# A change to a kernel

A Trainium2 kernel in raw Bass. Each change is traced through the code before it is run; then its result is given, and at the end why.

## The inputs

From the reference program:

~~~python
D_MODEL = 2048
BATCH = 1
SEQ = 256
DEPTH = 2
N_MIXERS = 2
N_RET_LAYERS = (DEPTH + 1) // 2
N_MLA_LAYERS = DEPTH // 2
EPS = 1e-6
ROPE_BASE = 10000.0
BLOCK = 128
RET_HEADS = 8
RET_DK = D_MODEL // RET_HEADS
RET_DV = 2 * RET_DK
RET_WIDTH = RET_HEADS * RET_DV
RET_QK = RET_HEADS * RET_DK
RET_IN = 2 * RET_QK + 2 * RET_WIDTH
MLA_HEADS = 16
MLA_NOPE = 128
MLA_ROPE = 64
MLA_V = 128
MLA_Q_RANK = 512
MLA_KV_RANK = 512
MLA_WIDTH = MLA_HEADS * MLA_V
MLA_IN = MLA_Q_RANK + MLA_KV_RANK + MLA_ROPE + MLA_WIDTH
DEPTH_2 = 1
HEAD_DIM = 64
N_FOX_HEADS = 16
N_DIL_HEADS = 16
FOX_WIDTH = N_FOX_HEADS * HEAD_DIM
DIL_WIDTH = N_DIL_HEADS * HEAD_DIM
MIX_WIDTH = FOX_WIDTH + DIL_WIDTH
ROPE_THETA = 500000.0
ROPE_DIM = HEAD_DIM // 4
DILATED_PAIRS = ((128, 1), (512, 4), (2048, 16))
Q_BLOCK = 128
PEER_HEADS = 8
PEER_N_KEYS = 128
PEER_N_EXPERTS = PEER_N_KEYS * PEER_N_KEYS
PEER_KEY_DIM = 256
PEER_HALF = PEER_KEY_DIM // 2
PEER_TOPK = 16
PEER_TOKEN_BLOCK = 128
def setup_inputs(seed=0):
    out = dict(first_inputs(seed))
    for name, value in second_inputs(seed + 1).items():
        if name != "x":
            out[name + "_2"] = value
    return out
def setup_inputs(seed=0):
    import zlib
    import numpy as np
    out = dict(_drawn_inputs(seed))
    spreads = {}
    factors = {'ada_b': 3.973,
     'ret_gn_g': 4.089,
     'mla_q_norm_g': 8.0,
     'mla_kv_norm_g': 7.938,
     'fox_out_gain_2': 19.013,
     'dil_out_gain_2': 18.431,
     'ffn_norm_gain_2': 34.31,
     'final_norm_gain_2': 7.443}
    for name, (base, spread) in spreads.items():
        noise = np.random.default_rng([zlib.crc32(name.encode()), seed]).standard_normal(out[name].shape)
        drawn = base * np.exp(spread * noise) if base else spread * noise
        out[name] = jnp.asarray(drawn.astype(out[name].dtype))
    for name, factor in factors.items():
        out[name] = (out[name] * factor).astype(out[name].dtype)
    return out
~~~

## The kernel

This version passes the check below. Parts that the changes do not touch are left out, as marked.

~~~python
from contextlib import ExitStack
import numpy as np
import concourse.bass as bass
from concourse import mybir
from concourse.alu_op_type import AluOpType as ALU
F = mybir.dt.float32
FR = mybir.dt.float32r
I32 = mybir.dt.int32
U32 = mybir.dt.uint32
ACT = mybir.ActivationFunctionType
AX = mybir.AxisListType
D = 2048
# ... lines 13 to 17 left out
NS = 4
# ... lines 19 to 79 left out
    def at(self, key):
        return self.sem, self.step * self.place[key]
    def to(self, key):
        self.made += 1
        assert self.place[key] == self.made, (key, self.made)
        return self.sem, self.step
# ... lines 86 to 88 left out
    def to(self):
        self.n += 1
        return self.sem, 1
    def at(self):
        return self.sem, self.n
def flat(x):
    return x.rearrange("p a b -> p (a b)")
def build(nc, A, out):
    ctx = ExitStack()
    with ctx:
# ... lines 99 to 113 left out
        bank = [ps[:, i, :] for i in range(8)]
        def at(off, *shape, of=arena):
            n = int(np.prod(shape))
            (lo_, _), seg = next((k, v) for k, v in of.items() if k[0] <= off and off + n <= k[1])
            a = seg[:, off - lo_:off - lo_ + n]
            if len(shape) == 2:
                a = a.rearrange("p (a b) -> p a b", a=shape[0])
            if len(shape) == 3:
                a = a.rearrange("p (a b c) -> p a b c", a=shape[0], b=shape[1])
            return a
# ... lines 124 to 161 left out
        cosR, sinR = at(W + 2048, 256), at(W + 2304, 256)
        QK = at(W + 2560, 4, 256)
        T1, T2 = at(W + 3584, 2, 256), at(W + 4096, 2, 256)
        VV = at(W + 4608, 2, 512)
        SD = at(W + 5632, 384)
        SG = at(W + 6016, 4, 256)
        YN = at(W + 7040, 2, 512)
        RQ = [at(W + 3840 + 256 * i, 256) for i in range(4)]
        YT = at(YG, 32, 256)
        YS = (at(16 * KB, 32, 256, of=arena_r), at(W, 32, 256, of=arena_r))
        ROWA, ROWB = at(YG, 128), at(YG + 128, 128)
        PI, PF = at(W + 2560, 256), at(W + 2816, 256)
        XN = at(YG, 2, D)
        TT = [at(YG + 4096 + 512 * i, 512) for i in range(2)]
        OT = at(YG, 2, 512)
        SQJ = [at(YG + 1024 + 512 * i, 512) for i in range(2)]
        OT2 = at(YG + 4096, 2, 512)
        SQJ2 = [at(YG + 5120 + 512 * i, 512) for i in range(2)]
        SGM = at(YG, 16, 256)
        CT = (at(YG + 4096, 8, 256, of=arena_r), at(YG + 6144, 8, 256, of=arena_r))
        TC_ = [at(W + 512 * i, 512) for i in range(2)]
        QN = [at(W + 1024 * i, 4, 256) for i in range(2)]
        KN = [at(W + 2048 + 1024 * i, 4, 256) for i in range(2)]
        VM = [at(W + 4096 + 1024 * i, 2, 512) for i in range(2)]
        QR = [at(W + 6144 + 512 * i, 2, 256) for i in range(2)]
        CTOK = GBA.rearrange("p (t n) -> p t n", t=2)
        RAW = at(144 * KB, 512)
        RT = [at(144 * KB + 512 + 512 * i, 512) for i in range(2)]
        OS = (at(16 * KB, 16, 256, of=arena_r), at(32 * KB, 16, 256, of=arena_r))
        DM, DC, DS = GBA[:, 0:384], GBA[:, 384:640], GBA[:, 640:896]
        O = at(YG, 2, D)
        FV, DV = at(YG + 4096, 2, 1024), at(YG + 6144, 2, 1024)
        FQ, FK, DQ, DK = (at(W + i * 2048, 8, 256) for i in range(4))
        RAW2 = [at(152 * KB, 512), at(144 * KB + 1408, 512)]
        RT2 = [at(152 * KB + 512 + 512 * i, 512) for i in range(2)]
        LF, LA, LM = (at(YG + 6144 + 256 * i, 256) for i in range(3))
        LT = at(152 * KB + 1536, 2, 128)
        NOT16 = st[:, 14:15]
        CN, CONE = at(144 * KB + 896, 256), at(144 * KB + 1152, 256)
        GATE = (cosM, sinM, KR)
        QT = at(YG + 4096, 16, 256)
        SC = [at(YG + 2048 * t, D) for t in range(2)]
        KT = at(W + 4352, 16, 128)
        FFG = at(W + 6400, G1C)
        XNT, HNG = at(144 * KB, 8, 256), at(144 * KB + 1792, 2, G1C)
        def column(o):
            cell = [o]
            def take_(*shape, of=arena):
                a = at(cell[0], *shape, of=of)
                cell[0] += int(np.prod(shape))
                return a, cell[0]
            return take_
        scratch, kept, kept2 = column(W), column(192 * KB + K_DM), column(192 * KB + K_PM)
        CA, EQ = scratch(4, 256)[0], scratch(64, 16)[0]
        VAL, IDX, IDF = scratch(16, 16)[0], scratch(16, 16)[0], scratch(16, 16)[0]
        TV, TC = scratch(8, 16)[0], scratch(128)[0]
        WK = scratch(256)[0]
        II = [scratch(128)[0] for _ in range(2)]
        IF, scratch_end = zip(*[scratch(128) for _ in range(2)])
        assert scratch_end[1] <= W + 4352
        EI, GT, HD = ([kept2(*n)[0] for _ in range(2)] for n in ((128,), (8, 16), (128,)))
        EF = [kept(2, 128)[0] for _ in range(2)]
        CFT = [EF[0][:, t, :] for t in range(2)]
        GS = kept(8)[0]
        EFR = [kept(2, 128, of=arena_r)[0] for _ in range(2)]
        SECOND = [kept(128)[0] for _ in range(2)]
        STEPN = kept(130)[0]
        STEP, NEG, POS = STEPN[:, 0:128], STEPN[:, 128:129], STEPN[:, 129:130]
        LESS = kept(128, of=arena_r)[0]
        IDR, kept_end = kept(128, of=arena_r)
        assert kept_end <= LBO + 4 * 384, kept_end - LBO
        abuf = [at(HLS + G1C * i, G1C) for i in range(7)]
        bbuf = [at(W + G1C * i, G1C) for i in range(4)]
# ... lines 235 to 242 stand in the diff
        G16 = at(144 * KB + 1536, 128)
# ... lines 244 to 250 stand in the diff
        def row_buf(n):
            r, i = row_slot(n)
            return (abuf, bbuf, ubuf, ubuf)[r][i]
        def before_row(n):
            last = max((m for m in range(n) if row_slot(m)[1] == row_slot(n)[1]), default=-1)
            return max(last, 255) if n >= 256 + 4 else last
        DIL_ORDER = (0, 2, 4, 1, 3, 5)
        plan = []
        raws = [at(RAWS + i * 1024, 1024) for i in range(8)]
        parts = [(at(HLS + i * 2048, 1024, of=arena_r), at(HLS + i * 2048 + 1024, 1024, of=arena_r)) for i in range(4)]
        def rows(src, k0, nk, c, n):
            return src[k0:k0 + nk * 128, c:c + n].rearrange("(k p) n -> p k n", p=128)
        def unit(src, k0, c, n=512, nk=2):
            return lambda ap: [(ap[:, 0:nk * n].rearrange("p (k n) -> p k n", k=nk), rows(src, k0, nk, c, n))]
        ticks = []
        def addw(fns, n=1024):
            for fn in fns:
                plan.append(("w", n, fn, None))
                if ticks and sum(p[0] == "w" for p in plan) % 9 in (1, 3, 5, 7, 8):
                    plan.append(ticks.pop(0))
        def ada_entry(layer, g, u):
            return ("ada", 1024, unit(A["ada_w"][layer], u * 256, g * 512), (layer, g, u))
        def mod_entry(q, k):
            def f(ap):
                cols_ = A["ada_w"][0][k * 128:(k + 1) * 128, 0:2 * D].rearrange("p (s n) -> p s n", s=2)
                return [(ap.rearrange("p (s n) -> p s n", s=2), cols_[:, :, q * 512:(q + 1) * 512])]
            return ("mod", 1024, f, (q, k))
        def cols512(src, c, nu=8):
            addw([unit(src, u * 256, c) for u in range(nu)])
        ret_in, ret_out = A["ret_w_in"][0], A["ret_w_out"][0]
        mla_in, mla_out = A["mla_w_in"][0], A["mla_w_out"][0]
        uq, ukv = A["mla_w_uq"][0], A["mla_w_ukv"][0]
        w2, wo2, pq = A["w_in_2"][0], A["w_out_2"][0], A["peer_query_2"][0]
        def qk_unit(h, u):
            def f(ap):
                v = ap.rearrange("p (k n) -> p k n", k=2)
                return [(v[:, :, 0:256], rows(ret_in, u * 256, 2, h * 256, 256)),
                        (v[:, :, 256:512], rows(ret_in, u * 256, 2, 2048 + h * 256, 256))]
            return f
        def head_units(src, c, hw, o, n):
            def part(a):
                def f(ap):
                    v = ap[:, 0:8 * n].rearrange("p (k h n) -> p k h n", k=2, h=4)
                    return [(v[:, k], src[(2 * a + k) * 128:(2 * a + k + 1) * 128, c:c + 4 * hw].rearrange(
                        "p (h n) -> p h n", h=4)[:, :, o:o + n]) for k in range(2)]
                return f
            return [part(0), part(1)]
        def kr_unit(a):
            def f(ap):
                v = ap.rearrange("p (k n) -> p k n", k=8)
                return [(v[:, :, j * 64:(j + 1) * 64], rows(mla_in, a * 1024, 8, 1024, 64)) for j in range(2)]
            return f
        plan += [mod_entry(0, k) for k in range(16)]
        for q in range(4):
            us = (2 * q, 2 * q + 1)
            for i, w in enumerate([qk_unit(0, u) for u in us] + [unit(ret_in, u * 256, 4096) for u in us]):
                plan.append(("w", 1024, w, None))
                if q < 3:
                    plan += [mod_entry(q + 1, 4 * i + k) for k in range(4)]
        cols512(ret_in, 8192)
        for n in range(16):
            for u in range(8):
                ticks.append(ada_entry(0, 8 + n, u) if n < 4 else ada_entry(1, n - 4, u))
        for h in range(1, 8):
            addw([qk_unit(h, u) for u in range(8)])
            cols512(ret_in, 4096 + h * 512)
            cols512(ret_in, 8192 + h * 512)
        for n in range(4):
            cols512(ret_out, n * 512, 16)
        assert not ticks
        cols512(mla_in, 0)
        cols512(mla_in, 512)
        cols512(mla_in, 1088)
# ... lines 324 to 371 left out
        before = {}
# ... lines 373 to 385 left out
        d_block = [dma_sig(f"d_block{i}", range(256 // NS)) for i in range(NS)]
# ... lines 387 to 464 left out
        rows_used = sig("rows_used", range(512))
        pairs64 = range(64)
        hid_stored = sig("hid_stored", pairs64)
# ... lines 468 to 475 left out
        rows_copied = sig("rows_copied", fours)
        multiplied, picked = sig("multiplied", fours), sig("picked", fours)
        first_hot = sig("first_hot", fours)
        compared, less_read, second_hot = sig("compared", fours), sig("less_read", fours), sig("second_hot", fours)
        built, stored = sig("built", fours), sig("stored", fours)
        block_used = sig("block_used", range(255))
        dense_made = sig("dense_made", range(4))
        gain_made = sig("gain_made", [0])
        dense_added = sig("dense_added", range(4))
        last_sq, last_sum = sig("last_sq", range(2)), sig("last_sum", range(2))
        last_root, last_made = sig("last_root", range(2)), sig("last_made", range(2))
        SUMS = bank[5][:, 0:128]
        BOTH = [ps[:, b:b + 2, :].rearrange("p b (k h i) -> p (b k) h i", k=2, h=2) for b in (1, 6)]
        BANK_OF = {(x, p): 4 + p % 2 if x == "N0" else (6, 7, 0, 1)[p] if x == "C" else p for x, p in pairs}
        GATE_BANK, FOX_BANK = (4, 6, 4, 6), (0, 2, 4, 6, 0, 2)
        def bank_of_pair(x, p):
            return bank[BANK_OF[x, p]]
        def raw_of(w):
            i = entry_of[w]
            return raws[i % 8][:, 0:plan[i][1]]
        def hi_of(w):
            return parts[w % 4][0][:, 0:plan[entry_of[w]][1]]
        def lo_of(w):
            return parts[w % 4][1][:, 0:plan[entry_of[w]][1]]
        def bc2(a):
            return a.unsqueeze(1).broadcast_to([128, 2, 256])
        halves2 = ((0, 128), (128, 384))
        def mla_units(i):
            each = (0,) * 12 + (3, 3, 3, 3, 2, 2)
            return range(sum(each[:i]), sum(each[:i + 1]))
        def fox_units(i):
            each = (0,) * 9 + (1, 2, 1, 2, 1, 2, 1, 2, 1, 1, 1, 1)
            return range(sum(each[:i]), sum(each[:i + 1])) if 0 <= i < 21 else ()
        down_rows, up_rows, down_blocks, up_blocks = A["down_rows"], A["up_rows"], A["down_blocks"], A["up_blocks"]
        PICK_AT = [146 + 5 * q // 4 for q in range(32)] + [187 + 2 * q for q in range(32)]
        HOT_AT = [192 + 2 * q for q in range(29)] + [250, 252]
        def sync(sp):
            sp.dma_start(ROWA[0:16, :], A["c"].rearrange("a (n p) -> (a n) p", p=128)).then_inc(*d_first.to(0))
            sp.dma_start(IDN, A["table"][:, K_ID:K_ID + 128]).then_inc(*d_first.to(1))
            def small_tensors():
                sp.dma_start(cst[:, K_ONE:K_DM], A["table"][:, K_ONE:K_DM]).then_inc(*d_cst.to("all"))
                r0 = 16
                for x, (name, n) in enumerate((("norm_g", 32), ("attn_norm_gain_2", 16), ("ffn_norm_gain_2", 16),
                                               ("mla_q_norm_g", 4), ("mla_kv_norm_g", 4), ("fox_out_gain_2", 8),
                                               ("dil_out_gain_2", 8)), 1):
                    sp.dma_start(ROWA[r0:r0 + n, :], A[name].rearrange("a (n p) -> (a n) p", p=128)).then_inc(*d_rows.to(x))
                    r0 += n
                sp.dma_start(ROWB[0:96, :], A["ada_b"].rearrange("a (n p) -> (a n) p", p=128)).then_inc(*d_rows.to(8))
                sp.dma_start(ROWB[96:128, :], A["ret_gn_g"].rearrange("a (n p) -> (a n) p", p=128)).then_inc(*d_rows.to(9))
            for i, (kind, n, fn, info) in enumerate(plan):
                if i == 6:
                    small_tensors()
                if i >= 8:
                    o = i - 8
                    if plan[o][0] == "mod":
                        sp.wait_ge(*(mod_t if plan[o][3][1] in TENSOR_K else ada_v).at(o))
                    elif plan[o][0] == "w":
                        sp.wait_ge(*lo_made.at(w_of[o]))
                    elif plan[o][0] == "ada":
                        sp.wait_ge(*ada_v.at(o))
                    else:
                        sp.wait_ge(*key_turned.at(2 * (o - key_entry) + 1))
                for dst, src in fn(raws[i % 8]):
                    sp.dma_start(dst, src).then_inc(wsem[i % 8], 16)
            for b in range(256):
                if b == 0:
                    sp.wait_ge(*hn_made.at(1))
                if b == 2:
                    sp.wait_ge(*sel_scored.at((1, 3)))
                if b >= NS:
                    sp.wait_ge(*block_used.at(b - NS))
                if b == 128:
                    sp.wait_ge(*block_used.at(127))
                if b == 130:
# ... lines 550 to 556 stand in the diff
            for t in range(2):
                sp.wait_ge(*last_made.at(t))
                sp.dma_start(out[0][t * 128:(t + 1) * 128, :], X[:, t, :]).then_inc(*d_out.to(t))
            sp.wait_ge(*d_out.at(1))
        def gpsimd(g):
            g.dma_start(X, A["x"][0].rearrange("(t p) d -> p t d", p=128)).then_inc(*d_x.to("all"))
            g.dma_start(PI.bitcast(I32), A["positions"][0].partition_broadcast(128)).then_inc(*d_pos.to("all"))
            g.dma_start(fb[0:16, 0:1], A["forget_bias_2"].rearrange("a n -> n a")).then_inc(*d_fb.to("all"))
            g.wait_ge(*gains.at(("N0", 1)))
            g.dma_start(flat(DTAB), A["decay"]).then_inc(*d_dec.to("all"))
            g.wait_ge(*rotated.at(("M", 3)))
            g.dma_start(GBA, A["final_norm_g"].partition_broadcast(128)).then_inc(*d_fg.to("all"))
            g.wait_ge(*fin_scaled.at((3, 1)))
            g.dma_start(GBA[:, 0:896], A["table"][:, K_DM:K_END]).then_inc(*d_tab.to("all"))
            g.wait_ge(*att_out.at(("L", 15)))
            g.dma_start(FFG, A["ffn_norm_gain_2"][0][D1:].partition_broadcast(128)).then_inc(*d_ff.to("all"))
            g.dma_start(STEPN, A["table"][:, K_STEP:K_ALL]).then_inc(*d_step.to("all"))
            g.wait_ge(*query_copied.at((3, 1)))
            for n in range(512):
                t, j = n // 128 % 2, n % 128
                if n < 256 and j % 64 == 0:
                    g.wait_ge(*chosen.at((t, j // 64)))
                if n == EARLY:
                    g.wait_ge(*gate_in.at(1))
                if n == RINGS[3][0] + 6:
                    g.wait_ge(*built.at((1, 31)))
                if before_row(n) >= 0:
                    g.wait_ge(*rows_used.at(before_row(n)))
                g.indirect_dma_start(
                    out=row_buf(n), out_offset=None, in_=down_rows if n < 256 else up_rows,
                    in_offset=bass.IndirectOffsetOnAxis(ap=EI[t][:, j:j + 1].bitcast(U32), axis=0)
                ).then_inc(*d_row[row_slot(n)[1]].to(n))
        def scalar(s):
            steps = Chain(sem("act_steps"))
            def cast(w):
                if w >= NW:
                    return
                s.wait_ge(*landed[entry_of[w]])
                if w >= 4:
                    s.wait_ge(*used_up.at(w - 4))
                s.copy(hi_of(w), raw_of(w)).then_inc(*hi_made.to(w))
            def turn(x, p, scale, bias, dst):
                T = TC_[p % 2] if x == "C" else flat(XNT[:, 2 * p:2 * p + 2, :]) if x == "E" and p < 4 else TT[p % 2]
                if p % 2:
                    s.wait_ge(*turned.at((x, p)))
                    if p >= 2:
                        s.wait_ge(*turn_lo.at((x, p - 2)))
                    for j in range(2):
                        k = 2 * p + j
                        o, i_, sc = T[:, j * 256:(j + 1) * 256], bank_of_pair(x, p)[:, j * 256:(j + 1) * 256], scale[:, k:k + 1]
                        if bias is None:
                            r = s.activation(o, i_, ACT.Copy, scale=sc)
                        else:
                            r = s.activation(o, i_, ACT.Identity, scale=sc, bias=bias[:, k:k + 1])
                    r.then_inc(*turn_a.to((x, p)))
                    s.wait_ge(*turn_a.at((x, p)))
                else:
                    s.wait_ge(*turn_v.at((x, p)))
                s.copy(flat(dst[0][:, 2 * p:2 * p + 2, :]), T).then_inc(*turn_hi.to((x, p)))
            def norm(x, col):
                s.activation(st[:, col:col + 2], st[:, col:col + 2], ACT.Sqrt, bias=epsc).then_inc(*root.to(x))
                s.wait_ge(*rstd.at(x))
                for n in range(4):
                    sl = slice(n * 512, (n + 1) * 512)
                    s.activation(XN[:, 1, sl], X[:, 1, sl], ACT.Copy, scale=st[:, col + 1:col + 2]).then_inc(*scaled_a.to((x, n)))
            def project_out(x, w0, units, done=0):
                for n in range(4):
                    for u in range(0 if n else done, units):
                        cast(w0 + n * units + u + 4)
                    for t in range(2):
                        junk = (SQJ2 if x == "O2" else SQJ)[t]
                        s.wait_ge(*out_added.at((x, n, t)))
                        if n:
# ... lines 630 to 637 left out
            def gate_copy(y, g):
                s.wait_ge(*gate_sum.at((y, g)))
                s.copy((GBA, GBB)[y][:, g * 512:(g + 1) * 512], bank[7]).then_inc(*gate_row.to((y, g)))
# ... lines 641 to 646 left out
            def flip_copy(x, i):
# ... lines 648 to 650 left out
                s.copy(PTB[i % 2], bank[6][:, 0:384]).then_inc(*flip_copied.to((x, i)))
# ... lines 652 to 670 left out
            def v_copy(h):
# ... lines 672 to 674 left out
                for t in range(2):
                    s.wait_ge(*(used_up if t else first_bank).at(w))
                    s.copy(VV[:, t, :], bank[2 + t]).then_inc(*v_copied.to((h, t)))
            def g_act(h):
# ... lines 679 to 681 left out
                for p in range(2):
                    s.wait_ge(*(used_up if p else first_bank).at(w))
                    s.activation(flat(SG[:, 2 * p:2 * p + 2, :]), bank[4 + p], ACT.Silu).then_inc(*g_silu.to((h, p)))
# ... lines 685 to 706 left out
            def ret_slab(i):
# ... lines 708 to 710 left out
                s.copy(flat(YS[0])[:, sl], flat(YT)[:, sl]).then_inc(*slab_hi.to(("Y", i)))
# ... lines 712 to 742 left out
            def silu_gate(g):
# ... lines 744 to 746 left out
                for p in range(2):
                    s.wait_ge(*(used_up if p else first_bank).at(w0 + 7))
                    s.activation(flat(SGM[:, 4 * g + 2 * p:4 * g + 2 * p + 2, :]), bank[GATE_BANK[g] + p],
# ... lines 750 to 757 left out
            s.copy(RAW[:, 0:256], bank[2][:, 0:256]).then_inc(*rot_copied.to("KR"))
            for g in range(1, 4):
                silu_gate(g)
            def lat_group(g):
# ... lines 762 to 764 left out
                for p in range(2):
                    s.wait_ge(*(used_up if p else first_bank).at(w0 + 1))
                    s.copy(flat(QN[a][:, 2 * p:2 * p + 2, :]), bank[p]).then_inc(*qn_copied.to((g, p)))
# ... lines 768 to 772 left out
                s.copy(RAW, bank[2]).then_inc(*rot_copied.to(("M", g)))
# ... lines 774 to 779 left out
                for t in range(2):
                    s.wait_ge(*(used_up if t else first_bank).at(w0 + 7))
                    s.copy(VM[a][:, t, :], bank[2 + t]).then_inc(*vm_copied.to((g, t)))
# ... lines 783 to 785 left out
            def slab(i):
                s.wait_ge(*att_out.at(("M", 4 * i + 3)))
                sl = slice(1024 * i, 1024 * i + 1024)
                s.copy(flat(OS[0])[:, sl], flat(SGM)[:, sl]).then_inc(*slab_hi.to(("S", i)))
# ... lines 790 to 815 left out
            for g in range(6):
# ... lines 817 to 819 left out
                for p in range(2):
                    s.wait_ge(*(used_up if p else first_bank).at(w0 + 7))
                    src = bank[FOX_BANK[g] + p]
                    if g < 4:
                        c = 4 * (g % 2) + 2 * p
                        d = flat((FQ if g < 2 else FK)[:, c:c + 2, :])
                        r = s.mul(d, src, 0.125) if g < 2 else s.copy(d, src)
                    else:
                        r = s.copy(FV[:, p, (g - 4) * 512:(g - 3) * 512], src)
# ... lines 829 to 834 left out
            def dil_groups():
                k = 0
                for j, g in enumerate(DIL_ORDER):
# ... lines 838 to 843 left out
                    for p in range(2):
                        s.wait_ge(*(used_up if p else first_bank).at(w0 + 7))
                        if g < 4:
                            if k >= 2:
                                s.wait_ge(*rotated.at(("D", k - 2)))
                            s.copy(RAW2[k % 2], bank[b0 + p]).then_inc(*rot_copied.to(("D", k)))
                            k += 1
                        else:
                            s.copy(DV[:, p, (g - 4) * 512:(g - 3) * 512], bank[b0 + p]).then_inc(*dv_copied.to((g - 4, p)))
# ... lines 853 to 862 left out
            for i in range(18):
                if i < 16:
                    exps("X", i)
                    next(work, None)
                if 0 <= i - 1 < 16:
                    flip_copy("X", i - 1)
            for i in range(22):
                if i < 16:
                    exps("L", i)
                if 0 <= i - 1 < 16:
                    flip_copy("L", i - 1)
                if i < 8:
                    next(work)
                if i == 1:
                    mix_part(0)
                if i in (8, 9):
                    for _ in work:
                        pass
                    turn("O", 2 * i - 16, colA[:, 88:104], None, HT)
                    turn("O", 2 * i - 15, colA[:, 88:104], None, HT)
                for u in fox_units(i - 1):
                    if u < 15:
                        cast(O3 + 4 + u)
                if i == 18:
                    mix_part(1)
            for p in range(4, 8):
                turn("O", p, colA[:, 88:104], None, HT)
                if p == 5:
                    cast(O3 + 4 + 15)
            for n in range(4):
                for u in range(4):
                    cast(O3 + 16 + 4 * n + u + 4)
                for t in range(2):
                    s.wait_ge(*out_added.at(("O3", n, t)))
                    if n:
                        s.wait_ge(*out_sq.at(("O3", n - 1, t)))
                    s.activation(SQJ[t], X[:, t, n * 512:(n + 1) * 512], ACT.Square, scale=float(D) ** -0.5,
                                 accum_out=SQ[:, t, n:n + 1]).then_inc(*out_sq.to(("O3", n, t)))
            s.wait_ge(*mean_sq.at("E"))
            norm("E", 20)
            for p in range(8):
                turn("E", p, colA[:, 64:80], None, HT)
            def sel_copy(t, g):
                s.wait_ge(*sel_scored.at((t, g)))
                s.wait_ge(*hn_made.at(1))
                s.copy(SC[t][:, g * 512:(g + 1) * 512], bank[4 + g]).then_inc(*sel_copied.to((t, g)))
            s.wait_ge(*turn_lo.at(("E", 7)))
            for g in range(4):
                for u in range(8):
                    cast(PQW + 8 * g + u + 4)
                    if g == 2 and u == 1:
                        sel_copy(0, 0)
                        sel_copy(0, 1)
                for p in range(2):
                    s.wait_ge(*(used_up if p else first_bank).at(PQW + 8 * g + 7))
                    c = 4 * g + 2 * p
                    s.copy(flat(QT[:, c:c + 2, :]), bank[2 * (g % 2) + p]).then_inc(*query_copied.to((g, p)))
            for t in range(2):
                for g in range(4):
                    if (t, g) not in ((0, 0), (0, 1)):
                        sel_copy(t, g)
            s.wait_ge(*d_step.at("all"))
            s.mul(LESS, STEP, -1.0)
            s.copy(IDR, IDN).then_inc(*rounded.to(0))
            def picks(t):
                s.wait_ge(*gate_in.at(t))
                s.activation(GT[t], GT[t], ACT.Exp).then_inc(*gate_exp.to(t))
                s.copy(flat(EFR[t]), flat(EF[t])).then_inc(*picks_rounded.to(t))
                s.wait_ge(*picks_turned.at(t))
                s.mul(SECOND[t], bank[t][:, 0:128], -1.0).then_inc(*turned_read.to(t))
            for q in pairs64:
                if q in (20, 40):
                    picks(q // 20 - 1)
# ... lines 936 to 945 stand in the diff
                if fours.index((t, q)) >= 2:
                    s.wait_ge(*rows_picked.at(fours[32 * t + q - 2]))
                if t:
                    r = s.activation(o, bank[2], ACT.Abs, bias=NEG)
                else:
                    r = s.activation(PH[q % 2], BOTH[q % 2][:, :, 1, :], ACT.Abs, bias=NEG)
                r.then_inc(*spread_read.to((t, q)))
                s.wait_ge(*spread_read.at((t, q)))
                s.activation(o, o, ACT.Relu, scale=-1.0, bias=1.0).then_inc(*pick_hot.to((t, q)))
            def rows_copy(t, q):
                s.wait_ge(*rows_picked.at((t, q)))
                if 32 * t + q >= 3:
                    s.wait_ge(*picked.at(fours[32 * t + q - 3]))
                s.copy(PR[(32 * t + q) % 3], bank[3 + q % 2]).then_inc(*rows_copied.to((t, q)))
            def store(t, q):
                s.wait_ge(*built.at((t, q)))
                s.copy(CO[t][:, :, 4 * q:4 * q + 4], bank[6 + q % 2].rearrange("p (t i) -> p i t", t=4)).then_inc(
                    *stored.to((t, q)))
            def gelu(t):
                s.wait_ge(*hid_all.at(t))
                s.activation(HD[t], HD[t], ACT.Gelu_apprx_tanh).then_inc(*gelud.to(t))
            def coefficients(t):
                s.wait_ge(*coef_turned.at(t))
                s.copy(CFT[t], bank[5 * t][:, 0:128]).then_inc(*coef_copied.to(t))
            def first_tile(q):
                o2 = OH2[0]
                if q < 32:
                    if q:
                        s.wait_ge(*built.at((0, q - 1)))
                    for k in range(4):
                        c = 4 * q + k
                        r = s.activation(o2[:, k, :], STEP, ACT.Abs, bias=SECOND[0][:, c:c + 1])
                    r.then_inc(*less_read.to((0, q)))
                    s.wait_ge(*less_read.at((0, q)))
                    s.activation(flat(o2), flat(o2), ACT.Relu, scale=-1.0, bias=1.0).then_inc(*second_hot.to((0, q)))
                if q:
                    store(0, q - 1)
            def second_tile(q):
                o2 = flat(OH2[q % 2])
                if q < 32:
                    s.wait_ge(*compared.at((1, q)))
                    s.wait_ge(*built.at(fours[max(31, 30 + q)]))
                    s.activation(o2, bank[2 + q % 2], ACT.Abs).then_inc(*less_read.to((1, q)))
                    s.wait_ge(*less_read.at((1, q)))
                    s.activation(o2, o2, ACT.Relu, scale=-1.0, bias=1.0).then_inc(*second_hot.to((1, q)))
                if q:
                    store(1, q - 1)
            for q in range(32):
                pick_hot_(0, q)
                if q:
                    rows_copy(0, q - 1)
            for q in range(33):
                if q < 32:
                    pick_hot_(1, q)
                rows_copy(*fours[31 + q])
                if q == 1:
                    gelu(0)
                if q == 3:
                    coefficients(0)
                if q >= 3:
                    first_tile(q - 3)
            first_tile(30)
            first_tile(31)
            gelu(1)
            first_tile(32)
            coefficients(1)
            for q in range(33):
                second_tile(q)
            s.wait_ge(*dense_made.at(3))
            for t in range(2):
                s.wait_ge(*rows_used.at(256 + 128 * t + 127))
                s.activation(SQE, X[:, t, D2:], ACT.Square, scale=float(D) ** -0.5,
                             accum_out=st[:, 24 + 3 * t:25 + 3 * t]).then_inc(*steps.to())
# ... lines 1019 to 1030 left out
        def vector(v):
# ... lines 1032 to 1087 left out
            def turn(x, p, scale, bias, dst):
                T = TC_[p % 2] if x == "C" else flat(XNT[:, 2 * p:2 * p + 2, :]) if x == "E" and p < 4 else TT[p % 2]
# ... lines 1090 to 1102 left out
                h, l = (flat(d[:, 2 * p:2 * p + 2, :]) for d in dst)
# ... lines 1104 to 1303 left out
            def ret_slab(i):
                sl = slice(1024 * i, 1024 * i + 1024)
                v.wait_ge(*slab_hi.at(("Y", i)))
                v.tensor_tensor(flat(YS[1])[:, sl], flat(YT)[:, sl], flat(YS[0])[:, sl].bitcast(F),
# ... lines 1308 to 1357 left out
            def lat_group(g):
# ... lines 1359 to 1365 left out
                rotate(("M", g), 2, 2, flat(QR[a]), cosM, sinM, RAW, RT, None)
                step(w0 + 4)
                step(w0 + 5)
                for p in range(2):
                    v.wait_ge(*(used_up if p else first_bank).at(w0 + 5))
                    v.tensor_copy(flat(KN[a][:, 2 * p:2 * p + 2, :]), bank[p]).then_inc(*kn_copied.to((g, p)))
# ... lines 1372 to 1378 left out
            def slab(i):
                sl = slice(1024 * i, 1024 * i + 1024)
                v.wait_ge(*slab_hi.at(("S", i)))
                v.tensor_tensor(flat(OS[1])[:, sl], flat(SGM)[:, sl], flat(OS[0])[:, sl].bitcast(F),
# ... lines 1383 to 1475 left out
            def dil_groups():
                late, n = [], 0
                for j, g in enumerate(DIL_ORDER):
# ... lines 1479 to 1487 left out
                    if g < 4:
                        for p in range(2):
                            c = 4 * (g % 2) + 2 * p
                            late.append((n, b0 + p, flat((DQ if g < 2 else DK)[:, c:c + 2, :]), 0.125 if g < 2 else None))
# ... lines 1492 to 1561 left out
            for p in range(8):
                turn("E", p, colA[:, 64:80], None, HT)
                if p < 4:
                    v.wait_ge(*key_turned.at(p))
                    v.tensor_copy(flat(KT[:, 4 * p:4 * p + 4, :]), bank[4 + p]).then_inc(*key_copied.to(p))
# ... lines 1567 to 1661 left out
            def pick(t, q):
# ... lines 1663 to 1665 left out
                if (t, q) == (0, 0):
                    v.wait_ge(*hid_stored.at(63))
# ... lines 1668 to 1683 left out
            def coefficients(t):
                v.wait_ge(*gelud.at(t))
                v.tensor_tensor(HD[t], HD[t], flat(GT[t]), ALU.mult).then_inc(*coef_made.to(t))
# ... lines 1687 to 1752 left out
        def tensor(pe):
# ... lines 1754 to 1851 left out
            def gate_rows(y, g):
# ... lines 1853 to 1855 left out
                pe.matmul(bank[7], ONES, flat(DG), start=True, stop=True).then_inc(*gate_sum.to((y, g)))
# ... lines 1857 to 2213 left out
                    c = 4 * (g % 2) + j
                    r = pe.transpose(bank[4 + g][:, j * 128:(j + 1) * 128], wk[:, c * 128:(c + 1) * 128], IDN)
                r.then_inc(*key_turned.to(g))
                free[4 + g] = key_copied.at(g)
            for p in range(8):
                turn("E", p, XN, normed("E"))
            def sel_scores(t, g):
                take(4 + g)
                pe.wait_ge(*query_copied.at((g, 1)))
                pe.wait_ge(*key_copied.at(g))
                for j in range(4):
                    r = pe.matmul(bank[4 + g][:, j * 128:(j + 1) * 128], QT[:, 4 * g + j, t * 128:(t + 1) * 128], KT[:, 4 * g + j, :],
                                  start=True, stop=True)
                r.then_inc(*sel_scored.to((t, g)))
                free[4 + g] = sel_copied.at((t, g))
            for g in range(4):
                b0 = 2 * (g % 2)
                take(b0)
                take(b0 + 1)
                for u in range(8):
                    unit_T(PQW + 8 * g + u, u, u == 7, b0, HT, site="E" if g == 0 else None)
                    if g == 2 and u == 1:
                        sel_scores(0, 0)
                        sel_scores(0, 1)
                for p in range(2):
                    free[b0 + p] = query_copied.at((g, p))
            for t in range(2):
                for g in range(4):
                    if (t, g) not in ((0, 0), (0, 1)):
                        sel_scores(t, g)
            def turn_picks(t):
                pe.wait_ge(*chosen.at((t, 1)))
                take(t)
                pe.transpose(bank[t][:, 0:128], EF[t][:, 1, :], IDN).then_inc(*picks_turned.to(t))
                free[t] = turned_read.at(t)
            for q in pairs64:
                if q in (20, 40):
                    turn_picks(q // 20 - 1)
                take(4 + q % 4)
                for j in range(2):
                    b = 2 * q + j
                    pe.wait_ge(*d_block[b % NS].at(b // NS))
                    w = sbuf[0][b % NS].rearrange("p (k i) -> p k i", i=128)
                    for k in range(D1 // 128):
                        r = pe.matmul(bank[4 + q % 4][:, j * 256:(j + 1) * 256], w[:, k, :], XNT[:, k, :],
                                      start=k == 0, stop=k == D1 // 128 - 1)
                    r.then_inc(*block_used.to(b))
                free[4 + q % 4] = hid_stored.at(q)
            def spread_(t, q):
                if q == 0:
                    pe.wait_ge(*picks_rounded.at(t))
                if t == 0:
                    b = (1, 6)[q % 2]
                    take(b)
                    for k in range(4):
                        r = pe.matmul(flat(BOTH[q % 2][:, k]), IDR[:, 4 * q + k:4 * q + k + 1].broadcast_to([128, 128]),
                                      flat(EFR[0]), start=True, stop=True)
                    r.then_inc(*spread.to((t, q)))
                    free[b] = free[b + 1] = multiplied.at((t, q))
                    return
                take(2)
                for k in range(4):
                    r = pe.matmul(bank[2][:, k * 128:(k + 1) * 128], IDR[:, 4 * q + k:4 * q + k + 1].broadcast_to([128, 128]),
                                  EFR[t][:, 1, :], start=True, stop=True)
                r.then_inc(*spread.to((t, q)))
                free[2] = spread_read.at((t, q))
            def less(t, q, p, b):
                take(b)
                pe.matmul(bank[b], EFR[t][:, p, :], IDR[:, 4 * q:4 * q + 4].unsqueeze(2).broadcast_to([128, 4, 128]),
                          start=True, stop=False)
                return pe.matmul(bank[b], IDR, LESS.unsqueeze(1).broadcast_to([128, 4, 128]), start=False, stop=True)
            def pick_rows(t, q):
                b = 3 + q % 2
# ... lines 2287 to 2293 stand in the diff
                    for k in range(4):
                        r = pe.matmul(bank[1][:, k * 128:(k + 1) * 128], IDR[:, 4 * q + k:4 * q + k + 1].broadcast_to([128, 128]),
                                      EFR[t][:, 0, :], start=True, stop=True)
                    free[1] = multiplied.at((t, q))
                r.then_inc(*rows_picked.to((t, q)))
                free[b] = rows_copied.at((t, q))
            def add_picked(t, q):
                pe.wait_ge(*multiplied.at((t, q)))
                for k in range(4):
                    n = 4 * q + k
                    r = pe.matmul(SUMS, WINDOW[:, 127 - n:255 - n], PR[(32 * t + q) % 3][:, k * 128:(k + 1) * 128],
                                  start=n == 0, stop=n == 127, skip_group_check=True)
                r.then_inc(*picked.to((t, q)))
                if q == 31:
                    free[5] = hid_all.at(t)
            def turn_coef(t):
                take(5 * t)
                pe.wait_ge(*coef_made.at(t))
                pe.transpose(bank[5 * t][:, 0:128], HD[t], IDN).then_inc(*coef_turned.to(t))
                free[5 * t] = coef_copied.at(t)
            def compare(t, q):
                b = t * (q % 2)
                r = less(t, q, 0, b)
                free[b] = first_hot.at((t, q))
                if t:
                    r = less(t, q, 1, 2 + b)
                    free[2 + b] = less_read.at((t, q))
                r.then_inc(*compared.to((t, q)))
            def build_(t, q):
                b = 6 + q % 2
                take(b)
                pe.wait_ge(*first_hot.at((t, q)))
                pe.wait_ge(*second_hot.at((t, q)))
                o1, o2 = (OH1[q % 2], OH2[q % 2]) if t else (OH1[0], OH2[0])
                for k in range(4):
                    r = pe.matmul(bank[b][:, k * 128:(k + 1) * 128], o1[:, k, :], o2[:, k, :], start=True, stop=True)
                r.then_inc(*built.to((t, q)))
                free[b] = stored.at((t, q))
            pe.wait_ge(*rounded.at(0))
            pe.wait_ge(*hid_stored.at(63))
            take(5)
            spread_(0, 0)
            for q in range(32):
                if q < 31:
                    spread_(0, q + 1)
                if q >= 2:
                    add_picked(0, q - 2)
                pick_rows(0, q)
            spread_(1, 0)
            add_picked(0, 30)
            for q in range(32):
                if q < 31:
                    spread_(1, q + 1)
                pick_rows(1, q)
                if q == 1:
                    take(5)
                add_picked(*fours[31 + q])
                if q == 2:
                    turn_coef(0)
                    compare(0, 0)
                if q >= 3:
                    build_(0, q - 3)
                    compare(0, q - 2)
            add_picked(1, 31)
            for q in (29, 30, 31):
                build_(0, q)
                if q < 31:
                    compare(0, q + 1)
            turn_coef(1)
            compare(1, 0)
            for q in range(32):
                if q < 31:
                    compare(1, q + 1)
                build_(1, q)
# ... lines 2368 to 2376 left out
            for i2 in range(128):
                pe.wait_ge(*d_block[i2 % NS].at((128 + i2) // NS))
                for t in range(2):
                    for b in range(2):
                        r = pe.matmul(bank[2 * t + b][:, 0:H2C], CO[t][:, i2, :], sbuf[1][i2 % NS][:, b * H2C:(b + 1) * H2C],
# ... lines 2382 to 2396 left out
def kernel(**inputs):
# ... lines 2398 to 2406 left out
    every["down_blocks"] = np.ascontiguousarray(
# ... lines 2408 to 2410 left out
    every["up_blocks"] = np.ascontiguousarray(rows[:, 0:D2].reshape(128, 128, D2).transpose(1, 0, 2))
    for name, a in every.items():
        arrays[f"in_{name}"] = a
        A[name] = nc.dram_tensor(f"in_{name}", a.shape, mybir.dt.from_np(a.dtype), kind="ExternalInput").ap()
# ... lines 2415 to 2418 left out
~~~

## The check

Each version is built for the chip and then run in the instruction-level simulator with its race detector on. The run must end, and the outputs must be finite and agree with the reference within bounds. A version can fail by a data race, a semaphore race, a deadlock, NaN or inf, wrong values, a read of memory that it has not written, or a refusal by the build. The simulator fills memory that was never written with NaN and refuses most reads of bytes that still belong to an earlier tile.

## Change 1, to the kernel above

~~~diff
--- before.py
+++ after.py
@@ -235,8 +235,8 @@
         ubuf = [at(W + G2C * i, G2C) for i in range(4)] + [HNG[:, i, 0:G2C] for i in range(2)] + [at(144 * KB, G2C)]
         sbuf = [[at(W + 8192 - n * (i + 1), n) for i in range(NS)] for n in (D1, D2)]
         big = nc.alloc_sbuf_tensor_at("big", [128, 32768], F, offset=base + 16 * 1024)[:, 0:32768]
-        DH = big.rearrange("p (i t) -> p i t", t=256)
-        I1_ORDER = [*range(64), *range(96, 128), *range(64, 96)]
+        DH = big.rearrange("p (t i) -> p t i", i=128)
+        DH1 = big[:, 0:16384].rearrange("p (t h i) -> p h t i", h=2, i=64)
         PH = [at(144 * KB + 512 * i, 4, 128) for i in range(2)]
         OH1, OH2 = [at(kept_end, 4, 128), PH[0]], [at(144 * KB + 1024, 4, 128), PH[1]]
         assert kept_end + 512 <= LBO + 4 * 384 + 360
@@ -244,7 +244,7 @@
         WINDOW = at(144 * KB + 1536, 255)
         SQE = at(16 * KB, G2C)
         PR = [at(W + 4608 + 512 * i, 512) for i in range(3)]
-        CO = [DH[:, :, 128 * t:128 * (t + 1)] for t in range(2)]
+        CO = [big[:, 16384 * t:16384 * (t + 1)].rearrange("p (i t) -> p i t", t=128) for t in range(2)]
         def row_slot(n):
             r = max(i for i, (first, _) in enumerate(RINGS) if n >= first)
             return r, (n - RINGS[r][0]) % RINGS[r][1]
@@ -550,7 +550,7 @@
                     sp.wait_ge(*picked.at((1, 31)))
                 if b == 131:
                     sp.wait_ge(*rows_used.at(255))
-                sp.dma_start(sbuf[b // 128][b % NS], down_blocks[I1_ORDER[b]] if b < 128 else up_blocks[b - 128]).then_inc(
+                sp.dma_start(sbuf[b // 128][b % NS], down_blocks[b] if b < 128 else up_blocks[b - 128]).then_inc(
                     *d_block[b % NS].to(b // NS))
                 if b == 131:
                     sp.dma_start(G16[0:16, :], A["final_norm_gain_2"].rearrange("(n p) -> n p", p=128)).then_inc(*d_f2.to("all"))
@@ -936,10 +936,18 @@
                 s.wait_ge(*block_used.at(2 * q + 1))
                 if q == 32:
                     s.wait_ge(*gate_in.at(1))
-                if q == 48:
                     s.wait_ge(*rows_used.at(EARLY - 1))
-                i1 = I1_ORDER[2 * q]
-                s.copy(flat(DH[:, i1:i1 + 2, :]), bank[4 + q % 4]).then_inc(*hid_stored.to(q))
+                    s.wait_ge(*hid_stored.at(31))
+                    for a in range(0, 128, 32):
+                        r = s.copy(DH[:, 128 + a:160 + a, 0:64], DH1[:, 1, a:a + 32, :])
+                    r.then_inc(*steps.to())
+                    s.wait_ge(*steps.at())
+                if q < 32:
+                    s.copy(DH1[:, :, :, 2 * q:2 * q + 2], bank[4 + q % 4].rearrange("p (i h t) -> p h t i", i=2, h=2)).then_inc(
+                        *hid_stored.to(q))
+                else:
+                    s.copy(DH[:, :, 2 * q:2 * q + 2], bank[4 + q % 4].rearrange("p (i t) -> p t i", i=2)).then_inc(
+                        *hid_stored.to(q))
             def pick_hot_(t, q):
                 o = flat(PH[q % 2])
                 s.wait_ge(*spread.at((t, q)))
@@ -2287,7 +2295,7 @@
                 take(b)
                 pe.wait_ge(*pick_hot.at((t, q)))
                 for k in range(4):
-                    r = pe.matmul(bank[b][:, k * 128:(k + 1) * 128], DH[:, :, 128 * t + 4 * q + k], PH[q % 2][:, k, :],
+                    r = pe.matmul(bank[b][:, k * 128:(k + 1) * 128], DH[:, 128 * t + 4 * q + k, :], PH[q % 2][:, k, :],
                               start=True, stop=True)
                 if t:
                     take(1)
~~~

### Trace

1. The hunks, in order.
 - Names: `DH` becomes token-major, "p (t i)", over `big` (32768 floats, 16 to 144 KB). `DH1` is a view of its first 16384 floats. `I1_ORDER` goes.
 - `CO[t]` becomes floats 16384t to 16384(t+1) of `big`, as (i t).
 - sync: `down_blocks[b]` replaces `down_blocks[I1_ORDER[b]]`.
 - scalar pair loop: `rows_used.at(EARLY - 1)` moves from q = 48 to q = 32. Four moving copies and a `steps` increment and wait are added. The stores become strided, from banks 4 to 7.
 - tensor `pick_rows`: the stationary operand is `DH[:, 128 * t + 4 * q + k, :]`.

2. Index algebra of the first stores. `DH1` places (t, h, i) at 128t + 64h + i. The PE writes bank 4+q%4 with `j * 256` plus the token, so "p (i h t)" with i=2, h=2, t=128 makes the token 128h+t. At q = 0, source and destination are both [128, 2, 128, 2], with destination steps 64, 128 and 1. At q = 31 the columns are 62:64. For h=0 the address 128t+i equals `DH[:, t, i]`, the final place. For h=1 it equals the address of `DH[:, t, 64+i]`, which is only a temporary place.

3. The move at q = 32. For a = 0, 32, 64, 96, `DH[:, 128 + a:160 + a, 0:64]` is [128, 32, 64] and `DH1[:, 1, a:a + 32, :]` is [128, 32, 64] with row step 128. The last trip reaches token 256 exactly. Destinations lie in floats 16384 and up, sources below, so there is no overlap. Each token of the second half receives its columns 0 to 63.

4. Could the move read unfinished stores, or could the q = 32 store overwrite sources not yet read? The sources were written on the same engine, and `s.wait_ge(*hid_stored.at(31))` waits for completion of the last of those stores. After the move, `r.then_inc(*steps.to())` sits on the fourth copy only. The Trainium skill gives ScalarE a strict FIFO queue, and the increment fires at that instruction's completion. `s.wait_ge(*steps.at())` then precedes the store that overwrites columns 64:66 of tokens 0 to 127. Both hazards have a wait.

5. Is `steps` used consistently? `to()` raises n and returns an increment of 1; `at()` returns the current n. The chain is created inside `scalar`, so the printed increments and waits belong to one engine in program order, and the later `*steps.to()` on `SQE` simply counts on from one higher. The numbering holds.

6. Later stores. At q = 32 to 63 the source is "p (i t) -> p t i", [128, 256, 2], and the destination `DH[:, :, 2 * q:2 * q + 2]` has the same shape; q = 63 writes columns 126:128. Together with steps 2 and 3, all 256 tokens by 128 columns are written, so no stale NaN remains in `DH`. Dtypes are fp32 on both sides, reading PSUM and writing SBUF, which ScalarE may do. Partitions stay in dim 0.

7. Expert numbering. Previously block `I1_ORDER[b]` went to position `I1_ORDER[b]`; now block b goes to position b. Position still equals block number, so the hot masks need no change.

8. Does q = 0 now touch memory that only a later q touched before? It spans all of floats 0 to 16383, 16 to 80 KB, where the previous store touched only 16 to 18 KB. Printed users of that range are arena_r buffers from 16 KB on (`OS`, `YS`), `SQE`, used only after `dense_made`, and probably `HT` and `raws`, whose offsets are left out. Query matmuls are ahead of the first `block_used` on the PE, and MATMULs finish in program order. `block_used.at(1)` therefore follows their operand reads; the low parts must have been made for those matmuls, and before them the last casts on ScalarE, whose results the low parts use. The former code had no extra printed wait for the range between q = 0 and q = 31. The printed lines show no live tenant.

9. The upper half. Earlier, floats 24576 and up were written from q = 32 behind `gate_in.at(1)`, and 16384 to 24575 from q = 48 behind `rows_used.at(EARLY - 1)`. The move and every later store touch both parts, and both waits now stand before the first such write. The moved wait closes the access to the early row buffers.

10. Can that earlier wait deadlock? Scalar at q = 32 needs the rows below `EARLY`. Gathers for those need `chosen` and earlier `rows_used`; the `gate_in.at(1)` wait on the gather queue comes only at n = `EARLY`. Vector produces `rows_used`. The first pick is at 146 in `PICK_AT` and waits `hid_stored.at(63)`; the former wait at q = 48 already required the early rows to precede that. What newly falls behind the wait is stores 32 to 47 and `picks(1)` at q = 40, with `gate_exp`, `picks_rounded` and `turned_read` of tile 1. If vector waited for `gate_exp.at(1)` before its last early row, a cycle would exist. Those vector lines are left out. The printed consumers of the gates, `coefficients`, come much later, so no printed edge closes a cycle.

11. PE during that stall. `take(4 + q % 4)` halts it some four pairs ahead, and sync halts on `block_used.at(b - NS)`. Nothing printed makes the early rows depend on those blocks. `turn_picks(1)` at q = 40 waits only `chosen`, and comes after the same stall. It adds no printed cycle.

12. `pick_rows`. `DH[:, 128 * t + 4 * q + k, :]` is [128, 128] at unit step, the same values as the former stride-256 column. For t=1, q=31, k=3 the token is 255. `pe.wait_ge(*hid_stored.at(63))` covers all stores, and scalar FIFO with step 4 covers the move.

13. `CO` no longer overlays its own tokens. `store(0, 0)` writes 128i + 0..3, that is, columns 0 to 3 of every tile-0 token in `DH`. Could a `pick_rows(0, …)` still need them? All 32 of these are issued in the first PE loop; `build_(0, 0)` comes at q = 3 of the second, and `store` waits `built.at((0, q))`. The reads are complete. Tile-1 tokens start at float 16384, outside `CO[0]`, so picks of tile 1 running beside `store(0, q)` are safe.

14. For tile 1, `build_(1, 0)` follows `pick_rows(1, 31)` in PE order, so `store(1, 0)` is likewise late enough. Shapes stay [128, 128, 4], and q = 31 fills columns 124:128. The final matmul's `CO[t][:, i2, :]` is now a unit-step [128, 128] with the same (i, t) meaning, leaving the values unchanged.

15. Weighing. Layout, coverage and ordering all agree. The riskiest new access is the move with the store that overwrites its source, closed by `s.wait_ge(*steps.at())`; the CO overlay is closed by the wait on `built`. The residual doubt is the hidden vector order around the earlier `rows_used.at(EARLY - 1)`, which could only show as a deadlock. A pass is forecast.

Verdict before the run: it passes the check (chance of passing: 79 in 100).

### Result

The version passed the check. It also gave the right result on a Trainium2 chip.

## Why change 1 passed

A near version failed with a data race:

~~~text
RaceCondition: Single-core race (core 0)
READ(big_62) without proper synchronization with prior op WRITE(big_62) which is Activation instruction #1013, but this READ is only synchronized with Activation instructions through #1012.
Prior Instruction I-6847 : ACT TensorCopy wait:S[block_used]>=60 out=[dt.float32@big_62_set+58:[[32768, 128], [64, 2], [128, 128], [1, 2]]] in=[dt.float32@ps_set+2560:[[4096, 128], [1, 256], [256, 2]]]  update:S[hid_stored]++1
Current Instruction I-6855 : ACT TensorCopy wait:S[rows_used]>=56 out=[dt.float32@big_62_set+16384:[[32768, 128], [128, 32], [1, 64]]] in=[dt.float32@big_62_set+64:[[32768, 128], [128, 32], [1, 64]]] 
~~~

From that version to this one:

~~~diff
--- before.py
+++ after.py
@@ -938,4 +938,5 @@
                     s.wait_ge(*gate_in.at(1))
                     s.wait_ge(*rows_used.at(EARLY - 1))
+                    s.wait_ge(*hid_stored.at(31))
                     for a in range(0, 128, 32):
                         r = s.copy(DH[:, 128 + a:160 + a, 0:64], DH1[:, 1, a:a + 32, :])
~~~

The place most likely to break is the move at q = 32. `DH1[:, 1, a:a + 32, :]` reads what the stores of q = 0 to 31 left there, and ACT wrote those shortly before. `s.wait_ge(*hid_stored.at(31))` holds the first copy until the last of them is complete.

The near version lacks only that line. Its message pairs the store at offset 58 (columns 58:60, so q = 29, source offset 2560 = bank 5, `block_used` >= 60) with the copy for a = 0, which reads at 64 and writes at 16384. It says the read is synchronized through Activation #1012, and the store is #1013.

An indirect chain covered q = 28: `block_used.at(65)` lies behind the PE's `take(4 + q % 4)` at q = 32, which waits `hid_stored.at(28)`. Stores 29 to 31 had no such chain.

The deciding rule comes from the message: a position behind another instruction on ACT's queue does not order a read after its write; a completion wait does. The next hazard, the q = 32 store overwriting columns 64:66, is closed by `s.wait_ge(*steps.at())`. The overlay of `CO[0]` is closed by `built.at((0, q))`, after every tile-0 pick. The version passed in the simulator and gave the right result on a chip.

The trace in hindsight. Step 4 decided it, naming `hid_stored.at(31)` as the closing wait; the near run confirms exactly that need.

Step 8 is false in a detail: "no extra printed wait for the range between q = 0 and q = 31". At q = 20 `picks(0)` runs, with `gate_in.at(0)` and `picks_turned.at(0)`, so the former stores from q = 20 on stood behind those waits too.

Step 11 is false in a detail as well: `turn_picks(1)` does not wait only `chosen`. It also calls `take(t)` for bank 1, whose last printed release before it is `query_copied.at((2, 1))`, far earlier, so the conclusion that no printed cycle is added stands.

Step 8 rests on left-out offsets for its conclusion about live tenants, and step 10 on left-out vector lines for the moved `rows_used.at(EARLY - 1)`. The simulator pass and the right chip result leave neither a race nor a deadlock seen there; they do not show the hidden lines themselves.

To carry over. When a change makes ACT reread SBUF that ACT itself has just written, look for a wait on the completion of the last of those writes; a chain through another engine may cover only the older ones.
